# A change to a kernel

A Trainium2 kernel in Tile. Each change is traced through the code before it is run; then its result is given, and at the end why.

## The inputs

From the reference program:

~~~python
D_MODEL = 1024
BATCH = 1
SEQ = 256
DEPTH = 1
HEAD_DIM = 64
DSA_GROUPS = ((128, 1), (512, 4), (2048, 16))
DSA_HEADS_PER_GROUP = 4
DSA_HEADS = DSA_HEADS_PER_GROUP * len(DSA_GROUPS)
MOBA_HEADS = 8
MOBA_BLOCK = 256
MOBA_TOPK = 3
MOBA_Q_CHUNK = 64
D_FF = ((8 * D_MODEL // 3 + 127) // 128) * 128
DSA_WIDTH = DSA_HEADS * HEAD_DIM
MOBA_WIDTH = MOBA_HEADS * HEAD_DIM
DSA_OUT = DSA_HEADS_PER_GROUP * HEAD_DIM
IN_WIDTH = 3 * DSA_WIDTH + 3 * MOBA_WIDTH + 2 * D_MODEL
EPS = 1e-6
NEG = -1e30
f32 = jnp.float32
MLA_HEADS = 8
MLA_NOPE_DIM = 64
MLA_ROPE_DIM = 32
MLA_QK_DIM = MLA_NOPE_DIM + MLA_ROPE_DIM
MLA_V_DIM = 64
MLA_WIDTH = MLA_HEADS * MLA_V_DIM
MLA_Q_RANK = 384
MLA_KV_RANK = 256
ROPE_THETA = 10000.0
Q_BLOCK = 128
GLA_HEADS = 4
GLA_DV = D_MODEL // 2
GLA_DK = GLA_DV // 2
GLA_HEAD_K = GLA_DK // GLA_HEADS
GLA_HEAD_V = GLA_DV // GLA_HEADS
GLA_GATE_RANK = 16
GLA_GATE_TAU = 16.0
GLA_CHUNK = 64
D_FF_2 = -(-8 * D_MODEL // (3 * 256)) * 256
def setup_inputs(seed=0):
    out = dict(first_inputs(seed))
    for name, value in second_inputs(seed + 1).items():
        if name != "x":
            out[name + "_2"] = value
    return out
def setup_inputs(seed=0):
    import zlib
    import numpy as np
    out = dict(_drawn_inputs(seed))
    spreads = {}
    factors = {'norm_ffn1': 4.603,
     'norm_mix': 5.305,
     'norm_ffn2': 5.871,
     'ln_mix_2': 3.692,
     'mla_norm_cq_2': 8.0,
     'mla_norm_ckv_2': 8.0,
     'gla_b_gate_2': 4.179,
     'gla_norm_2': 8.0,
     'ln_ffn_2': 12.385,
     'final_norm_2': 8.064}
    for name, (base, spread) in spreads.items():
        noise = np.random.default_rng([zlib.crc32(name.encode()), seed]).standard_normal(out[name].shape)
        drawn = base * np.exp(spread * noise) if base else spread * noise
        out[name] = __import__('jax').numpy.asarray(drawn.astype(out[name].dtype))
    for name, factor in factors.items():
        out[name] = (out[name] * factor).astype(out[name].dtype)
    return out
~~~

## The kernel

This version passes the check below. Parts that the changes do not touch are left out, as marked.

~~~python
import math
from contextlib import ExitStack
import numpy as np
import concourse.bass as bass
import concourse.tile as tile
from concourse import mybir
from concourse._compat import with_exitstack
import concourse._compat as _compat
def _warn_once_fixed(msg, *args, **kwargs):
    kwargs.pop("level", None)
_compat.warn_once_per_call_stack = _warn_once_fixed
_compat.log.warn_once_per_call_stack = _warn_once_fixed
# ... lines 13 to 21 left out
OP = mybir.AluOpType
AX = mybir.AxisListType
P = 128
S = 256
D = 1024
DFF = 2816
BIG = 1e30
EPS = 1e-6
RAW_BUFS = 4
HL_BUFS = 10
HL_LAG = 2
SLOTS = 34
# ... lines 34 to 48 stand in the diff
         "b": (6.283203125, -1.7814338207244873e-05, -3.4824552130885422e-09)}
INV_FREQ = (1.0, 0.5623413324356079, 0.3162277638912201, 0.17782793939113617, 0.10000000149011612,
            0.05623412877321243, 0.03162277862429619, 0.017782794311642647, 0.009999999776482582,
            0.005623413249850273, 0.003162277862429619, 0.0017782794311642647,
            0.0010000000474974513, 0.000562341301701963, 0.0003162277862429619,
            0.00017782794020604342)
class WeightStream:
    def __init__(self, nc, raw_pool, hl_pool):
        self.nc, self.raw_pool, self.hl_pool = nc, raw_pool, hl_pool
        self.raws, self.subs, self.index = [], [], {}
        self.raw_tile, self.split_tile = {}, {}
        self.ndma = self.nsplit = self.ndone = 0
        self.hold = False
    def add(self, key, w, k0, nk, c0, ncol, kbase=0, raw=2048):
        per = 1
        while per * 2 * ncol <= 1024:
            per *= 2
        chunk = max(per, raw // (per * ncol) * per)
        for r0 in range(0, nk, chunk):
            rn = min(chunk, nk - r0)
            self.raws.append((w, k0 + r0, rn, c0, ncol))
            for s0 in range(r0, r0 + rn, per):
                n = min(per, r0 + rn - s0)
                for k in range(n):
                    self.index[key, kbase + s0 + k] = (len(self.subs), k)
                self.subs.append((len(self.raws) - 1, s0 - r0, n, s0 + n == r0 + rn))
    def pump(self, upto=None):
        while True:
# ... lines 77 to 87 left out
    def _dma(self, i):
        w, k0, nk, c0, ncol = self.raws[i]
        t = self.raw_pool.tile([P, nk, ncol], F32, name=f"wr{i}", tag="wr", bufs=RAW_BUFS)
        src = w[k0 * P:(k0 + nk) * P, c0:c0 + ncol].rearrange("(a p) c -> p a c", p=P)
        self.nc.sync.dma_start(t, src)
        self.raw_tile[i] = t
    def _split(self, i):
# ... lines 95 to 99 left out
        self.nc.scalar.activation(hi, raw, AF.Copy)
        self.nc.vector.tensor_tensor(lo, raw, hi.bitcast(F32), op=OP.subtract)
        self.split_tile[i] = (hi, lo)
        if last:
            del self.raw_tile[r]
# ... lines 105 to 108 left out
    def free(self, key, k):
        i, j = self.index[key, k]
        if j == self.subs[i][2] - 1:
            assert i == self.ndone, (key, k, i, self.ndone)
            del self.split_tile[i]
# ... lines 114 to 122 left out
def tile_hybrid_mla_gla(ctx: ExitStack, tc: tile.TileContext, a, out, stop=None):
    nc = tc.nc
    consts = ctx.enter_context(tc.tile_pool(name="consts", bufs=1))
# ... lines 126 to 135 left out
    def slot(shape, dt=F32):
        return slots.tile(shape, dt, name=nm("s"), tag="s", bufs=SLOTS)
    def tiny(n, dt=F32):
        return small.tile([P, n], dt, name=nm("t"), tag="t", bufs=24, padded_shape=[P, 16])
    def bank(tag):
        return psum.tile([P, 512], F32, name=nm("p"), tag=tag,
                         bufs={"gu": 3, "acc": 5}[tag])
    def mm3(acc, xh, xl, wh, wl, start, stop):
        nc.tensor.matmul(acc, xh, wh, start=start, stop=False)
        nc.tensor.matmul(acc, xh, wl, start=False, stop=False)
        nc.tensor.matmul(acc, xl, wh, start=False, stop=stop)
    ws = WeightStream(nc, raw_pool, hl_pool)
    w = {k: (v[0] if len(v.shape) == 3 else v) for k, v in a.items()}
    FFC = [(c, min(512, DFF - c)) for c in range(0, DFF, 512)]
    def plan_ffn(g, u, d, first=False):
        nchunk = len(FFC)
        def down(c):
            c0, wd = FFC[c]
            ws.add(d, w[d], c0 // P, wd // P, 0, D, c0 // P)
        for c, (c0, wd) in enumerate(FFC):
            for m in (g, u):
                if first and c == 0 and m == g:
                    for k, n in ((0, 2), (2, 2), (4, 4)):
                        ws.add((m, c), w[m], k, n, c0, wd, k)
                else:
                    ws.add((m, c), w[m], 0, 8, c0, wd)
# ... lines 162 to 164 left out
    def plan_a(name, c0, wd):
        ws.add((name, c0), w[name], 0, w[name].shape[0] // P, c0, wd)
    def plan_rows(name):
        ws.add(name, w[name], 0, w[name].shape[0] // P, 0, w[name].shape[1])
    def plan_halves(*names):
        for name in names:
            for n in range(2):
                ws.add((name, n), w[name], 0, w[name].shape[0] // P, n * 512, 512)
    plan_ffn("ffn1_gate", "ffn1_up", "ffn1_down", True)
    QA, KA, VA, QB, KB, VB, GA = 0, 768, 1536, 2304, 2816, 3328, 3840
    for c0, wd in ((VA, 512), (VB, 512), (VA + 512, 256),
                   (QB, 512), (KB, 512), (QA, 512), (QA + 512, 256), (KA, 512), (KA + 512, 256),
                   (GA, 512), (GA + 512, 512), (GA + 1024, 512), (GA + 1536, 512)):
        plan_a("w_in", c0, wd)
# ... lines 179 to 182 left out
    for c0, wd in ((CQ, 384), (GV, 512), (GLR, 272), (GLR + 272, 256), (GQK, 512),
                   (CKV, 288)):
        plan_a("w_in_2", c0, wd)
# ... lines 186 to 188 left out
    for c0, wd in ((GA2, 512), (GA2 + 512, 512), (GA2 + 1024, 512), (GA2 + 1536, 512)):
        plan_a("w_in_2", c0, wd)
    plan_halves("gla_w_o_2", "mla_w_o_2")
    plan_rows("w_out_2")
    plan_ffn("ffn_w_gate_2", "ffn_w_up_2", "ffn_w_down_2")
    x = [consts.tile([P, D], F32, name=f"x{t}") for t in range(2)]
    GROWS = [("norm_ffn1", 8), ("norm_mix", 8), ("norm_ffn2", 8), ("norm_final", 8), ("ln_mix_2", 8),
             ("ln_ffn_2", 8), ("mla_norm_cq_2", 3), ("mla_norm_ckv_2", 2), ("gla_norm_2", 1),
             ("gla_b_gate_2", 2)]
    grow = consts.tile([P, P], F32, name="grow")
    nc.scalar.preload_act_table_set("silu_and_others")
    dist_i = consts.tile([P, P], I32, name="dist_i")
    nc.gpsimd.iota(dist_i, pattern=[[-1, P]], base=0, channel_multiplier=1)
    ident = consts.tile([P, P], F32, name="ident")
    nc.vector.tensor_scalar(ident, dist_i, 0.0, None, op0=OP.is_equal)
    mhalf = consts.tile([P, 8], F32, name="mhalf")
    nc.vector.memset(mhalf, -0.5)
    goff, r = {}, 0
    for name, n in GROWS:
        src = a[name].rearrange("o (r c) -> (o r) c", c=P) if len(a[name].shape) == 2 else \
            a[name].rearrange("(r c) -> r c", c=P)
        (nc.scalar if r == 0 else nc.gpsimd).dma_start(grow[r:r + n, :], src)
        goff[name] = r
        r += n
    NG = r
    for n in range(2):
        nc.sync.dma_start(x[0][:, n * 512:(n + 1) * 512], a["x"][0, 0:P, n * 512:(n + 1) * 512])
    ws.pump(0)
    posi = consts.tile([P, 2], I32, name="posi")
    nc.gpsimd.dma_start(posi, a["positions_2"].rearrange("o (t p) -> p (o t)", p=P))
    wg2 = consts.tile([16, S], F32, name="wg2")
    nc.gpsimd.dma_start(wg2, w["gla_w_gate2_2"])
    gain0 = consts.tile([P, 8], F32, name="gain0")
    gains = consts.tile([P, NG], F32, name="gains")
    def load_gains(dst, n):
        p = bank("acc")
        nc.tensor.transpose(p[:, 0:n], grow[0:n, :], ident[0:n, 0:n])
        nc.vector.tensor_copy(dst, p[:, 0:n])
    def rstd_of(ss, n, width=1):
        ms, r = tiny(width), tiny(width)
        nc.gpsimd.tensor_scalar(ms, ss, 1.0 / n, EPS, op0=OP.mult, op1=OP.add)
        nc.gpsimd.tensor_tensor(r, ms, mhalf[:, 0:width], op=OP.pow)
        return r
    def norm_stat(xt, n):
        junk = [slot([P, 512]) for _ in range((n + 511) // 512)]
        ss = tiny(2)
        if n <= 512:
            nc.scalar.activation(junk[0][:, :n], xt, AF.Square, accum_out=ss[:, 0:1])
            return rstd_of(ss[:, 0:1], n)
        for h in range(2):
            nc.scalar.activation(junk[h], xt[:, h * 512:(h + 1) * 512], AF.Square,
                                 accum_out=ss[:, h:h + 1])
        tot = tiny(1)
        nc.gpsimd.tensor_tensor(tot, ss[:, 0:1], ss[:, 1:2], op=OP.add)
        return rstd_of(tot, n)
    class FT:
        def __init__(self, nk):
            self.hi = [slot([P, 2, S], F32R) for _ in range((nk + 1) // 2)]
            self.lo = [slot([P, 2, S], F32R) for _ in range((nk + 1) // 2)]
        def h(self, k, t=None):
            v = self.hi[k // 2][:, k % 2, :]
            return v if t is None else v[:, t * P:(t + 1) * P]
        def l(self, k, t=None):
            v = self.lo[k // 2][:, k % 2, :]
            return v if t is None else v[:, t * P:(t + 1) * P]
    def put(parts, pump=None):
        srcs = []
        for ft, k0, n, t, p, gain in parts:
            src = p[:, :n * P].rearrange("p (a c) -> p a c", c=P)
            if gain is not None:
                g = slot([P, n, P])
                nc.vector.tensor_tensor(g, src, gain.unsqueeze(2).to_broadcast([P, n, P]), op=OP.mult)
                src = g
            srcs.append(src)
        for i, ((ft, k0, n, t, p, gain), src) in enumerate(zip(parts, srcs)):
            prs = [(src[:, j:min(n, j + 2), :], ft.hi[(k0 + j) // 2], ft.lo[(k0 + j) // 2], min(2, n - j))
                   for j in range(0, n, 2)]
            for s_, h_, l_, m in prs:
                nc.scalar.activation(h_[:, 0:m, t * P:(t + 1) * P], s_[:, 0:m, :], AF.Copy)
            for s_, h_, l_, m in prs:
                nc.vector.tensor_tensor(l_[:, 0:m, t * P:(t + 1) * P], s_[:, 0:m, :],
                                        h_[:, 0:m, t * P:(t + 1) * P].bitcast(F32), op=OP.subtract)
            if pump:
                ws.pump(pump[i])
    def xpose(ft, t, src, gain, tag, pump=None):
        parts = []
        for half in range(2):
            p = bank(tag)
            for j in range(4):
                c = (half * 4 + j) * P
                nc.tensor.transpose(p[:, j * P:(j + 1) * P], src[:, c:c + P], ident)
            parts.append((ft, half * 4, 4, t, p, gain[:, half * 4:half * 4 + 4]))
        put(parts, pump)
    def ffn(g, u, d, xT, rstd, pend, finish, startup=False, mid=None):
# ... lines 283 to 285 left out
        def evac_g(c, t, p):
            s_ = slot([P, 512])
            nc.scalar.activation(s_[:, :FFC[c][1]], p[:, :FFC[c][1]], AF.Silu, scale=rstd[t])
            h[c, t] = s_
        def evac_u(c, t, p):
            s_ = h[c, t]
            wd = FFC[c][1]
            nc.vector.scalar_tensor_tensor(s_[:, :wd], p[:, :wd], rstd[t], s_[:, :wd],
                                           op0=OP.mult, op1=OP.mult)
        def part(m, c, t, p, ks):
            wd = FFC[c][1]
            for k in ks:
                wh, wl = ws.get((m, c), k)
                mm3(p[:, :wd], xT.h(k, t), xT.l(k, t), wh, wl, k == 0, k == 7)
        def trans(c, t):
            if c not in hT:
                hT[c] = FT(FFC[c][1] // P)
            p = bank("acc")
            n = FFC[c][1] // P
            for j in range(n):
                nc.tensor.transpose(p[:, j * P:(j + 1) * P], h[c, t][:, j * P:(j + 1) * P], ident)
            put([(hT[c], 0, n, t, p, None)])
            del h[c, t]
        acc = [[None, None], [None, None]]
        def down(c, t, k, ns=(0, 1)):
            wh, wl = ws.get(d, k)
            kk = k - FFC[c][0] // P
            for n in ns:
                if acc[t][n] is None:
                    acc[t][n] = bank("acc")
                cs = slice(n * 512, (n + 1) * 512)
# ... lines 317 to 321 left out
        if startup:
            for m in (g, u):
                ps_ = [bank("gu"), bank("gu")]
                for k0 in range(0, 8, 2):
                    for t in range(2):
# ... lines 327 to 329 left out
                        if k0 == 6:
                            (evac_g if m == g else evac_u)(0, t, ps_[t])
                    free(m, 0, range(k0, k0 + 2))
        else:
            for t in range(2):
                for m in (g, u):
                    p = bank("gu")
# ... lines 337 to 343 left out
        for c in range(1, nch):
# ... lines 345 to 347 left out
            for m in (g, u):
                ps_ = [bank("gu"), bank("gu")]
                for k0 in range(0, 8, nk):
                    ks = range(k0, k0 + nk)
                    for t in range(2):
                        part(m, c, t, ps_[t], ks)
                        if k0 + nk == 8:
                            (evac_g if m == g else evac_u)(c, t, ps_[t])
                    free(m, c, ks)
                    if nk == 2 and m == g and k0 in (2, 6):
                        trans(c - 1, k0 // 4)
                if nk == 4:
                    trans(c - 1, 0 if m == g else 1)
# ... lines 361 to 366 left out
        ka = list(range(FFC[c - 1][0] // P, FFC[c][0] // P))
        kb = list(range(FFC[c][0] // P, DFF // P))
        for i, k in enumerate(ka):
            down(c - 1, 0, k)
            if i in (0, 2):
                trans(c, i // 2)
        for k in kb:
            down(c, 0, k)
        nx = finish(0, acc[0], (0, 1))
        for n in range(2):
            for i, k in enumerate(ka + kb):
                cc = c - 1 if i < len(ka) else c
                if n and i == len(ka):
# ... lines 380 to 390 left out
    def run_all(gen):
        for _ in gen:
            pass
    def weave(main, side, period):
        at, due = 0, period
        for n in main:
            at += n
            while at >= due:
                due += period * (next(side, None) or 1)
    def gemm_a(name, c0, wd, xT, evac):
        ps_ = [bank("gu"), bank("gu")]
        for k0 in range(0, 8, 2):
            for t in range(2):
                for k in (k0, k0 + 1):
                    wh, wl = ws.get((name, c0), k)
                    mm3(ps_[t][:, :wd], xT.h(k, t), xT.l(k, t), wh, wl, k == 0, k == 7)
                if t:
                    ws.free((name, c0), k0)
                    ws.free((name, c0), k0 + 1)
                if k0 == 6:
                    evac(t, ps_[t])
                yield 6 * wd
    def gemm_b(name, c0, wd, xT, evac):
        for i in range(wd // P):
            if i % 2 == 0:
                p = bank("gu")
            ap = p[:, (i % 2) * S:(i % 2 + 1) * S]
            cs = slice(i * P, (i + 1) * P)
            for k in range(8):
                wh, wl = ws.get((name, c0), k)
# ... lines 421 to 423 left out
                if i == wd // P - 1:
                    ws.free((name, c0), k)
                if k == 7 and i % 2:
                    evac(i // 2, p)
                if k % 4 == 3:
                    yield 12 * S
    def rows_bcast(rstd):
        r = slot([P, S])
        b = [slot([P, P]) for _ in range(2)]
        for t in range(2):
            nc.gpsimd.tensor_copy(b[t], rstd[t].to_broadcast([P, P]))
        def go():
            p = bank("acc")
            for t in range(2):
                nc.tensor.transpose(p[:, t * P:(t + 1) * P], b[t], ident)
# ... lines 439 to 488 stand in the diff
        nc.gpsimd.iota(di[:, P:384], pattern=[[-1, S]], base=P, channel_multiplier=1)
        df = slot([P, 384])
        nc.vector.tensor_copy(df, di)
        mask = consts.tile([P, 384], F32, name="d_mask")
        nc.vector.tensor_scalar(mask, df, 0.0, BIG, op0=OP.is_lt, op1=OP.mult)
        causal = consts.tile([P, 384], F32, name="d_causal")
        nc.vector.tensor_tensor(causal, df, mask, op=OP.add)
        res = []
        for gi, (window, dil) in enumerate(((128, 1), (512, 4), (2048, 16))):
            d = consts.tile([P, 384], F32, name=f"d_g{gi}")
            inv = slot([P, 384])
            if dil == 1:
                nc.vector.tensor_scalar(inv, df, float(window), BIG, op0=OP.is_gt, op1=OP.mult)
            else:
                m = slot([P, 384], I32)
                nc.vector.tensor_scalar(m, di, dil - 1, None, op0=OP.bitwise_and)
                nc.vector.tensor_scalar(inv, m, 0.0, BIG, op0=OP.is_gt, op1=OP.mult)
# ... lines 506 to 518 stand in the diff
            nc.tensor.transpose(p[:, j * P:(j + 1) * P], src[:, j * P:(j + 1) * P], ident)
        put([(ft, k0, n, t, p, gain)])
    st = {"xT": None, "rstd": [None, None]}
    def gain_of(name):
        return gains[:, goff[name]:goff[name] + 8]
    def new_xT(t):
        if t == 0:
            st["xT"], st["rstd"] = FT(8), [None, None]
    half_sums = {}
    def half_stat(t, ns):
        if t not in half_sums:
            half_sums[t] = tiny(2)
        ss = half_sums[t]
        for n in ns:
            nc.scalar.activation(slot([P, 512]), x[t][:, n * 512:(n + 1) * 512], AF.Square,
                                 accum_out=ss[:, n:n + 1])
        if 1 in ns:
            del half_sums[t]
            tot = tiny(1)
            nc.gpsimd.tensor_tensor(tot, ss[:, 0:1], ss[:, 1:2], op=OP.add)
            return rstd_of(tot, D)
    def resid(t, acc, scale, ns):
        for n in ns:
            xs = x[t][:, n * 512:(n + 1) * 512]
            if scale == 1.0:
                nc.vector.tensor_tensor(xs, acc[n], xs, op=OP.add)
            else:
                nc.vector.scalar_tensor_tensor(xs, acc[n], scale, xs, op0=OP.mult, op1=OP.add)
# ... lines 547 to 549 left out
    def gemm_first(chunks, xT, pend):
        for t in range(2):
            for i, (name, c0, wd, evac) in enumerate(chunks):
                p = bank("gu")
                for k in range(8):
                    if t == 0 and i == 1 and k == 4:
                        pend()
                    wh, wl = ws.get((name, c0), k)
                    mm3(p[:, :wd], xT.h(k, t), xT.l(k, t), wh, wl, k == 0, k == 7)
                    if t == 1:
                        ws.free((name, c0), k)
                evac(t, p)
    def scaled(dst, p, r):
        nc.scalar.activation(dst, p, AF.Copy, scale=r)
    def chain(*gens):
        for g in gens:
            yield from g
    class Gates:
        def __init__(self):
            self.g = [[[slot([P, 512]) for n in range(2)] for t in range(2)] for m in range(2)]
            self.raw, self.on = [], False
        def put(self, i, t, p, r):
            g_ = self.g[i // 2][t][i % 2]
            if self.on:
                nc.scalar.activation(g_, p, AF.Sigmoid, scale=r)
            else:
                scaled(g_, p, r)
                self.raw.append(g_)
        def turn(self):
            self.on = True
            for g_ in self.raw:
                nc.scalar.activation(g_, g_, AF.Sigmoid)
    def merge(gates, pairs, wout, nxt, side, period):
        mT = FT(8)
        g = gates.g
        def trans(t, n):
            trans_rows(mT, 4 * n, t, g[0][t][n], 4, "gu")
        def up(j, t, n):
            name, yT, nk, m = pairs[j]
            p = bank("gu")
            for k in range(nk):
                wh, wl = ws.get((name, n), k)
                mm3(p, yT.h(k, t), yT.l(k, t), wh, wl, k == 0, k == nk - 1)
                if t:
                    ws.free((name, n), k)
            nc.vector.tensor_tensor(g[m][t][n], p, g[m][t][n], op=OP.mult)
            if j:
                nc.vector.tensor_tensor(g[0][t][n], g[0][t][n], g[1][t][n], op=OP.add)
        def first():
            for n in range(2):
                for t in range(2):
                    up(0, t, n)
                    yield 3 * 512 * pairs[0][2]
        while not gates.on:
            next(side)
        weave(first(), side, period)
# ... lines 606 to 616 stand in the diff
            for k in range(8):
                wh, wl = ws.get(wout, k)
# ... lines 619 to 626 stand in the diff
                    ws.free(wout, k)
                    if k == 2 and nx:
                        nx()
            nx = nxt(t, acc)
        ws.resume()
        return nx
    def mixer1(xT, rstd, pend, nxt):
        va = [[slot([P, 512]), slot([P, 256])] for t in range(2)]
        vb = [slot([P, 512]) for t in range(2)]
        gemm_first((("w_in", VA, 512, lambda t, p: scaled(va[t][0], p, rstd[t])),
                    ("w_in", VB, 512, lambda t, p: scaled(vb[t], p, rstd[t]))), xT, pend)
# ... lines 638 to 640 left out
        Rb = R.unsqueeze(1).to_broadcast([P, 2, S])
        def qk(n, scale):
            tiles = [slot([P, 2, S]) for _ in range(n)]
            def evac(i, p):
                src = p.rearrange("p (a c) -> p a c", c=S)
                if scale:
                    nc.vector.scalar_tensor_tensor(tiles[i], src, scale, Rb, op0=OP.mult, op1=OP.mult)
                else:
                    nc.vector.tensor_tensor(tiles[i], src, Rb, op=OP.mult)
            def get(h):
                return tiles[h // 4][(h % 2) * 64:(h % 2) * 64 + 64, (h // 2) % 2, :]
            return evac, get
        eq, qb = qk(2, -0.125)
        run_all(gemm_b("w_in", QB, 512, xT, eq))
        ek, kb = qk(2, None)
# ... lines 656 to 699 stand in the diff
            return lambda i, p: e(i + n, p)
        def main1():
            yield from gemm_b("w_in", QA, 512, xT, eqa)
            yield from gemm_b("w_in", QA + 512, 256, xT, off(eqa, 2))
            yield from gemm_b("w_in", KA, 512, xT, eka)
            yield from gemm_b("w_in", KA + 512, 256, xT, off(eka, 2))
        gt = Gates()
        side = chain(moba(), dsa())
        weave(main1(), side, PER1)
        def main2():
            for i in range(4):
                yield from gemm_a("w_in", GA + 512 * i, 512, xT, lambda t, p: gt.put(i, t, p, rstd[t]))
        weave(main2(), side, PER2)
        return merge(gt, (("w_up_b", ybT, 4, 1), ("w_up_a", yaT, 2, 0)), "w_out", nxt, side, PER4)
    def rope_tables():
        c = RANGE
        iv = consts.tile([P, 16], F32, name="iv")
        for i, v in enumerate(INV_FREQ):
            nc.vector.memset(iv[:, i:i + 1], v)
        pf = consts.tile([P, 2], F32, name="posf")
        nc.vector.tensor_copy(pf, posi)
        def new():
            return consts.tile([P, 32], F32, name=nm("rp"))
        V = nc.vector
        def rint(dst, src, scale):
            V.tensor_scalar(dst, src, scale, MAGIC, op0=OP.mult, op1=OP.add)
            V.tensor_scalar(dst, dst, -MAGIC, None, op0=OP.add)
        def minus(r, src, k):
            V.scalar_tensor_tensor(r, src, -k, r, op0=OP.mult, op1=OP.add)
        r, n1, na, nb, n2, q = (new() for _ in range(6))
        for t in range(2):
            V.tensor_scalar(r[:, t * 16:(t + 1) * 16], iv, pf[:, t:t + 1], None, op0=OP.mult)
        rint(n1, r, 1.0 / (8192 * math.pi))
        rint(na, n1, 1.0 / 512)
        V.tensor_scalar(na, na, 512.0, None, op0=OP.mult)
        V.tensor_tensor(nb, n1, na, op=OP.subtract)
        minus(r, na, c["a"][0])
        minus(r, nb, c["a"][0])
        V.scalar_tensor_tensor(q, n1, -c["a"][1], r, op0=OP.mult, op1=OP.add)
# ... lines 739 to 743 left out
        V.tensor_scalar(q, n1, c["a"][3], None, op0=OP.mult)
# ... lines 745 to 747 left out
        V.tensor_tensor(r, r, q, op=OP.subtract)
        V.tensor_scalar(q, r, PI_IN, 2 * math.pi, op0=OP.is_gt, op1=OP.mult)
        V.tensor_tensor(r, r, q, op=OP.subtract)
        V.tensor_scalar(q, r, -PI_IN, 2 * math.pi, op0=OP.is_lt, op1=OP.mult)
        V.tensor_tensor(r, r, q, op=OP.add)
        V.scalar_tensor_tensor(q, r, -1.0, r, op0=OP.mult, op1=OP.max)
        V.tensor_scalar(q, q, -1.0, math.pi / 2, op0=OP.mult, op1=OP.add)
        cc = consts.tile([P, 2, 32], F32, name="rope_c")
        sn = consts.tile([P, 2, 32], F32, name="rope_s")
        r3, q3 = (v.rearrange("p (t c) -> p t c", c=16) for v in (r, q))
        for h in range(2):
            nc.scalar.activation(cc[:, :, h * 16:(h + 1) * 16], q3, AF.Sin)
            nc.scalar.activation(sn[:, :, h * 16:(h + 1) * 16], r3, AF.Sin, scale=(-1.0, 1.0)[h])
        return cc, sn
    def rope(v, t, n):
        cc, sn = tables
        cb = cc[:, t, :].unsqueeze(1).to_broadcast([P, n, 32])
        u1, u2 = slot([P, n, 32]), slot([P, n, 32])
        G = nc.gpsimd
        G.tensor_tensor(u1, v, cb, op=OP.mult)
        for h in range(2):
            o_, i_ = slice(h * 16, h * 16 + 16), slice(16 - h * 16, 32 - h * 16)
            G.tensor_tensor(u2[:, :, o_], v[:, :, i_],
                            sn[:, t, o_].unsqueeze(1).to_broadcast([P, n, 16]), op=OP.mult)
        G.tensor_tensor(v, u1, u2, op=OP.add)
    def gla_consts():
# ... lines 774 to 779 left out
        xf, up = slot([P, P]), slot([P, P])
        nc.vector.tensor_copy(xf, xx)
        nc.vector.tensor_scalar(up, dist_i, 0.0, None, op0=OP.is_lt)
        nc.vector.tensor_tensor(xf, xf, up, op=OP.mult)
        masks = {}
        for b in (2, 4, 8, 16, 32, 64, 128):
            m = consts.tile([P, P], U8, name=f"lm{b}")
# ... lines 787 to 789 left out
        for b in (64, 128):
            k = consts.tile([P, S], F32, name=f"keep{b}")
# ... lines 792 to 795 left out
    def mixer2(xT, rstd, pend, nxt):
        cq = [slot([P, 384]) for _ in range(2)]
        ckv = [slot([P, 288]) for _ in range(2)]
        glr = [tiny(16) for _ in range(2)]
        og = [slot([P, 512]) for _ in range(2)]
        def ev_lr(t, p):
            scaled(glr[t], p[:, :16], rstd[t])
            nc.scalar.activation(og[t][:, 0:256], p[:, 16:272], AF.Silu, scale=rstd[t])
        def ev_og(t, p):
            nc.scalar.activation(og[t][:, 256:512], p[:, :256], AF.Silu, scale=rstd[t])
        gv = [slot([P, 512]) for _ in range(2)]
# ... lines 807 to 809 left out
        Rb = R.unsqueeze(1).to_broadcast([P, 2, S])
# ... lines 811 to 813 left out
        gqk = [slot([P, 2, S]) for _ in range(2)]
        def ev_qk(i, p):
            src = p.rearrange("p (a c) -> p a c", c=S)
            nc.vector.scalar_tensor_tensor(gqk[i], src, (0.125, 1.0)[i], Rb, op0=OP.mult, op1=OP.mult)
        qt = [[slot([P, 4, 96]) for _ in range(2)] for _ in range(2)]
        kt = [[slot([P, 4, 96]) for _ in range(2)] for _ in range(2)]
        vm = [slot([P, 8, 64]) for _ in range(2)]
        qT = [slot([P, 2, S]) for _ in range(4)]
        kT = [slot([P, 2, S]) for _ in range(4)]
        def small_gemm(key, yT, nk, cs, evac, last):
            for t in range(2):
                p = bank("gu")
# ... lines 826 to 832 left out
                yield 3 * nk * n
        def mla_proj():
            yield from gemm_b("w_in_2", GQK, 512, xT, ev_qk)
            ready.add("gqk")
            for t in range(2):
                rq[t] = norm_stat(cq[t], 384)
                trans_rows(cqT, 0, t, cq[t], 3, gain=gains[:, goff["mla_norm_cq_2"]:][:, 0:3])
            yield from gemm_a("w_in_2", CKV, 288, xT, lambda t, p: scaled(ckv[t], p[:, :288], rstd[t]))
            for t in range(2):
                rkv[t] = norm_stat(ckv[t][:, 0:256], 256)
                rope(ckv[t][:, 256:288].unsqueeze(1), t, 1)
            for c in range(2):
# ... lines 845 to 847 left out
                yield from small_gemm(("mla_w_uq_2", 384 * c), cqT, 3, slice(0, 384), ev_q, True)
                trans_rows(ckvT, 0, c, ckv[c], 2, gain=gains[:, goff["mla_norm_ckv_2"]:][:, 0:2])
            for c in range(2):
                def ev_kv(t, p):
# ... lines 852 to 854 left out
                    nc.gpsimd.tensor_copy(kt[t][c][:, :, 64:96],
                                          ckv[t][:, 256:288].unsqueeze(1).to_broadcast([P, 4, 32]))
                yield from small_gemm("mla_w_ukv_2", ckvT, 2, slice(c * 512, (c + 1) * 512), ev_kv, c == 1)
        def mla_heads():
            while "mla" not in ready:
                yield
            for c in range(2):
                for src, dst, sc in ((qt, qT, -(96.0 ** -0.5)), (kt, kT, None)):
                    for t in range(2):
                        p = bank("acc")
                        for h in range(4):
                            nc.tensor.transpose(p[0:96, h * P:(h + 1) * P], src[t][c][:, h, :], ident)
                        for h2 in range(2):
                            d_ = dst[2 * c + h2][0:96, :, t * P:(t + 1) * P]
                            s_ = p[0:96, h2 * 256:(h2 + 1) * 256].rearrange("p (a c) -> p a c", c=P)
                            if sc:
                                nc.vector.tensor_scalar(d_, s_, sc, None, op0=OP.mult)
                            else:
# ... lines 873 to 890 stand in the diff
            bc_go()
            yield
            gT = slot([16, S])
            p = bank("acc")
            for t in range(2):
                nc.tensor.transpose(p[0:16, t * P:(t + 1) * P], glr[t], ident)
            nc.vector.tensor_copy(gT, p[0:16, 0:S])
            while "og" not in ready:
                yield
            nc.scalar.preload_act_table_set("natural_log_exp_and_others")
            yield
            p = bank("acc")
            for ct in range(2):
                nc.tensor.matmul(p[:, ct * S:(ct + 1) * S], wg2[:, ct * P:(ct + 1) * P], gT,
                                 start=True, stop=True)
            ab, mn = slot([P, 2, S]), slot([P, 2, S])
            for ct in range(2):
                b = gains[:, goff["gla_b_gate_2"] + ct:goff["gla_b_gate_2"] + ct + 1]
                z = p[:, ct * S:(ct + 1) * S]
                nc.scalar.activation(ab[:, ct, :], z, AF.Abs, bias=b)
                nc.vector.tensor_scalar(mn[:, ct, :], z, b, 0.0, op0=OP.add, op1=OP.min)
            nc.scalar.activation(ab, ab, AF.Exp, scale=-1.0)
            nc.scalar.activation(ab, ab, AF.Ln, bias=1.0)
            nc.vector.tensor_tensor(mn, mn, ab, op=OP.subtract)
            bc = {}
            for b in (128, 64):
                bc[b] = slot([P, 2, S])
                for ct in range(2):
                    nc.vector.tensor_tensor_scan(bc[b][:, ct, :], keep[b], mn[:, ct, :], 0.0,
                                                 op0=OP.mult, op1=OP.add)
            yield Y1
            gq, gk = gqk
            A = [slot([P, 2, 2, P]) for _ in range(2)]
            A01 = [slot([P, 2, P]) for _ in range(2)]
            levels = [1, 2, 4, 8, 16, 32, 64, 128, 256]
            X, E = {1: (gk, gq)}, {}
            def blk(v, b):
                return v.rearrange("p a (n b) -> p (a n) b", b=b)
            def dist(b):
                hb, n = b // 2, 512 // b
                E[b] = slot([P, 2, S])
                s3 = blk(bc[128 if b >= 128 else 64], b)
                c = hb if b == S else b
                nc.vector.tensor_tensor(blk(E[b], b)[:, :, 0:c], s3[:, :, 0:c],
                                        s3[:, :, hb - 1:hb].to_broadcast([P, n, c]), op=OP.subtract)
            def decay(b):
                hb, e3 = b // 2, blk(E[b], b)
                src = blk(bc[128], b) if b == S else e3
                nc.scalar.activation(e3[:, :, hb:b], src[:, :, hb:b], AF.Exp, scale=1.0 / 16)
                nc.scalar.activation(e3[:, :, 0:hb], e3[:, :, 0:hb], AF.Exp, scale=-1.0 / 16)
            def decayed(b):
                hb, e3 = b // 2, blk(E.pop(b), b)
                x_ = slot([P, 2, S])
                x3 = blk(x_, b)
                nc.vector.tensor_tensor(x3[:, :, 0:hb], blk(gk, b)[:, :, 0:hb], e3[:, :, 0:hb], op=OP.mult)
                nc.vector.tensor_tensor(x3[:, :, hb:b], blk(gq, b)[:, :, hb:b], e3[:, :, hb:b], op=OP.mult)
                X[b] = (x_, x_)
            def level_mm(X, Y, r, tiles):
                p = bank("acc").rearrange("p (h t c) -> p h t c", t=2, c=P)
                rs = slice(r * 64, r * 64 + 64)
                for h in range(2):
                    for n, (jt, it) in enumerate(tiles):
                        nc.tensor.matmul(p[:, h, n, :], X[rs, h, jt * P:(jt + 1) * P],
# ... lines 954 to 957 left out
            def take_level(b, ps_):
                for r, p in enumerate(ps_):
                    if b == S:
                        nc.vector.tensor_copy(A01[r], p[:, :, 0, :])
                    elif b == 1:
                        nc.vector.tensor_tensor(flat(A[r]), flat(p),
                                                ident.unsqueeze(1).to_broadcast([P, 4, P]), op=OP.mult)
                    else:
                        nc.vector.copy_predicated(flat(A[r]),
                                                  lmask[b].unsqueeze(1).to_broadcast([P, 4, P]), flat(p))
            n, ps_ = len(levels), {}
            for i in range(-2, n + 1):
                while i == 0 and "gqk" not in ready:
                    yield
                if 0 <= i < n:
                    b = levels[i]
                    tiles = ((0, 1),) if b == S else ((0, 0), (1, 1))
                    ps_[i] = [level_mm(*X[b], r, tiles) for r in range(2)]
                    del X[b]
# ... lines 977 to 980 left out
                if i >= 1:
                    take_level(levels[i - 1], ps_.pop(i - 1))
                if 1 <= i + 3 < n:
                    dist(levels[i + 3])
                yield YG if i < n else Y2
            o = [bank("acc"), bank("acc")]
            for h in range(4):
                c = slice(h * P, (h + 1) * P)
# ... lines 989 to 992 left out
            ys = []
            for t in range(2):
                ss = tiny(4)
# ... lines 996 to 1022 left out
        gt = Gates()
# ... lines 1024 to 1039 left out
        def f(t, acc, ns=(0, 1)):
# ... lines 1041 to 1068 left out
    d_mask, d_causal, d_dsa = dist
# ... lines 1070 to 1136 left out
~~~

## The check

Each version is built for the chip and then run in the instruction-level simulator with its race detector on. The run must end, and the outputs must be finite and agree with the reference within bounds. A version can fail by a data race, a semaphore race, a deadlock, NaN or inf, wrong values, a read of memory that it has not written, or a refusal by the build. The simulator fills memory that was never written with NaN and refuses most reads of bytes that still belong to an earlier tile. Tile gives a tile its slot at its first write; tiles of one tag take their slots in the order in which the code first writes them, while other ready work may be reordered; a deadlock over slots is found when the kernel is built.

## Change 1, to the kernel above

~~~diff
--- before.py
+++ after.py
@@ -34,15 +34,20 @@
 PER1 = 4600
 PER2 = 4600
 PER3 = 4300
+LAG1 = 2
+LAG2 = 4
+LAG3 = 2
+KA1 = 0
+KA2 = 1
 PER4 = 4600
-PER5 = 4600
-Y1 = 4
+PER5 = 5000
+Y1 = 1
 Y2 = 1
-Y3 = 4
+Y3 = 5
 Y4 = 2
 Y5 = 2
 Y6 = 2
-YG = 1.2
+YG = 1.3
 MAGIC = 12582912.0
 PI_IN = 3.1415925
 RANGE = {"a": (25736.0, -0.072967529296875, -1.4264136552810669e-05, 1.0195435606874526e-09),
@@ -439,50 +444,95 @@
             nc.scalar.activation(r, p[:, 0:S], AF.Copy)
         return r, go
     SPAN = ((0, P), (P, 3 * P))
-    def attention(heads, qT, kT, v, y, lsum, bias_of, group, lag):
-        n = len(heads)
-        sc, pt, mn = {}, {}, {}
-        for step in range(n + lag + 1):
-            i = step
-            if i < n:
-                h = heads[i]
-                b = bias_of(h)
-                p = bank("acc")
-                q, k = qT(h), kT(h)
-                nc.tensor.matmul(p[:, 0:P], q[:, 0:P], k[:, 0:P], start=True, stop=True)
-                nc.tensor.matmul(p[:, P:3 * P], q[:, P:S], k, start=True, stop=True)
-            i = step - 1
-            if 0 <= i < n and i % group == group - 1:
-                for j in range(i - group + 1, i + 1):
+    def attention(pairs, qT, kT, v, out, bias_of, group, lag, after_exp=None):
+        n = len(pairs)
+        sc, pt, mn, y = {}, {}, {}, [None]
+        def scores(i):
+            p = [bank("acc"), bank("acc")]
+            for t, (b0, b1) in enumerate(SPAN):
+                for a_, h in enumerate(pairs[i]):
+                    nc.tensor.matmul(p[a_][:, b0:b1], qT(h)[:, t * P:(t + 1) * P], kT(h)[:, 0:b1 - b0],
+                                     start=True, stop=True)
+            return p
+        def minima(i, ps_):
+            b = [bias_of(h) for h in pairs[i]]
+            sc[i], m = [slot([P, 384]) for _ in range(2)], tiny(4)
+            for t, (b0, b1) in enumerate(SPAN):
+                for a_ in range(2):
+                    c = slice(2 * a_ + t, 2 * a_ + t + 1)
+                    init = 3e38 if i % group == 0 else mn[i // group][:, c]
+                    nc.vector.tensor_tensor_reduce(sc[i][a_][:, b0:b1], ps_[a_][:, b0:b1], b[a_][:, b0:b1],
+                                                   1.0, init, OP.add, OP.min, m[:, c])
+            mn[i // group] = m
+        def softmax(g):
+            l, m = tiny(4 * group), mn.pop(g)
+            for j in range(group):
+                for a_ in range(2):
                     for t, (b0, b1) in enumerate(SPAN):
-                        nc.scalar.activation(sc[j][:, b0:b1], sc[j][:, b0:b1], AF.Exp,
-                                             bias=mn[i // group][t], scale=-1.0, accum_out=lsum(t, j))
-            i = step
-            if i < n:
-                s_ = slot([P, 384])
-                sc[i] = s_
-                m = [tiny(1), tiny(1)]
-                for t, (b0, b1) in enumerate(SPAN):
-                    init = 3e38 if i % group == 0 else mn[i // group][t]
-                    nc.vector.tensor_tensor_reduce(s_[:, b0:b1], p[:, b0:b1], b[:, b0:b1], 1.0, init,
-                                                   OP.add, OP.min, m[t])
-                mn[i // group] = m
-            i = step - lag
-            if 0 <= i < n:
+                        c = 2 * a_ + t
+                        s_ = sc[g * group + j][a_][:, b0:b1]
+                        nc.scalar.activation(s_, s_, AF.Exp, bias=m[:, c:c + 1], scale=-1.0,
+                                             accum_out=l[:, 4 * j + c:4 * j + c + 1])
+            for j in range(1, group):
+                nc.gpsimd.tensor_tensor(l[:, 0:4], l[:, 0:4], l[:, 4 * j:4 * j + 4], op=OP.add)
+            for j in range(group):
+                for a_ in range(2):
+                    for t, (b0, b1) in enumerate(SPAN):
+                        c = 2 * a_ + t
+                        s_ = sc[g * group + j][a_][:, b0:b1]
+                        nc.gpsimd.tensor_scalar(s_, s_, l[:, c:c + 1], None, op0=OP.divide)
+        def turned(i):
+            pt[i] = []
+            for a_ in range(2):
                 p = bank("acc")
                 for j in range(3):
-                    nc.tensor.transpose(p[:, j * P:(j + 1) * P], sc[i][:, j * P:(j + 1) * P], ident)
-                pt[i] = slot([P, 384])
-                nc.scalar.activation(pt[i], p[:, 0:384], AF.Copy)
-                del sc[i]
-            i = step - lag - 1
+                    nc.tensor.transpose(p[:, j * P:(j + 1) * P], sc[i][a_][:, j * P:(j + 1) * P], ident)
+                e = slot([P, 384])
+                nc.scalar.activation(e, p[:, 0:384], AF.Copy)
+                pt[i].append(e)
+            del sc[i]
+        def values(g):
+            if g % 2 == 0:
+                y[0] = bank("acc")
+            c0 = g % 2 * S
+            for i in range(g * group, (g + 1) * group):
+                st, sp = i == g * group, i == (g + 1) * group - 1
+                for t in range(2):
+                    for a_, h in enumerate(pairs[i]):
+                        nc.tensor.matmul(y[0][a_ * 64:a_ * 64 + 64, c0 + t * P:c0 + S], v(h, t),
+                                         pt[i][a_][:, t * S:S + t * P], start=st and t == 0,
+                                         stop=sp and t == 1)
+                del pt[i]
+            ys = y[0][:, c0:c0 + S]
+            nc.scalar.activation(out.h(g), ys, AF.Copy)
+            nc.vector.tensor_tensor(out.l(g), ys, out.h(g).bitcast(F32), op=OP.subtract)
+            if g % 2:
+                y[0] = None
+        for step in range(n + lag + 1):
+            i, some = step - 1, False
+            ps_ = None
+            if step < n:
+                ps_, some = scores(step), True
+            if 0 <= i < n and i % group == group - 1:
+                softmax(i // group)
+                some = True
+                if i == n - 1 and after_exp:
+                    after_exp()
+            if step < n:
+                minima(step, ps_)
+            del ps_
+            if some:
+                yield
+            i, some = step - lag, False
             if 0 <= i < n:
-                h, e = heads[i], pt.pop(i)
-                st, sp = i % group == 0, i % group == group - 1
-                nc.tensor.matmul(y(0, h), e[:, 0:P], v(h, 0), start=st, stop=sp)
-                nc.tensor.matmul(y(1, h), e[:, P:2 * P], v(h, 0), start=st, stop=False)
-                nc.tensor.matmul(y(1, h), e[:, 2 * P:384], v(h, 1), start=False, stop=sp)
-            yield
+                turned(i)
+                some = True
+            i -= 1
+            if 0 <= i < n and i % group == group - 1:
+                values(i // group)
+                some = True
+            if some:
+                yield
     def build_dist():
         di = slot([P, 384], I32)
         nc.gpsimd.iota(di[:, 0:P], pattern=[[-1, P]], base=0, channel_multiplier=1)
@@ -506,13 +556,6 @@
             nc.vector.tensor_tensor(d, causal, inv, op=OP.add)
             res.append(d)
         return mask, causal, res
-    def norm_y(y, lsum, nh, wd):
-        rl = tiny(nh)
-        nc.vector.reciprocal(rl, lsum)
-        o = slot([P, nh, wd])
-        nc.vector.tensor_tensor(o, y.rearrange("p (h d) -> p h d", d=wd),
-                                rl.unsqueeze(2).to_broadcast([P, nh, wd]), op=OP.mult)
-        return o.rearrange("p h d -> p (h d)")
     def trans_rows(ft, k0, t, src, n, tag="acc", gain=None):
         p = bank(tag)
         for j in range(n):
@@ -606,11 +649,10 @@
         run_all(side)
         up(1, 0, 0)
         up(1, 1, 0)
+        up(1, 0, 1)
         trans(0, 0)
-        up(1, 0, 1)
+        up(1, 1, 1)
         trans(1, 0)
-        up(1, 1, 1)
-        trans(0, 1)
         nx = None
         for t in range(2):
             acc = [bank("acc"), bank("acc")]
@@ -619,8 +661,8 @@
                 for n in range(2):
                     cs = slice(n * 512, (n + 1) * 512)
                     mm3(acc[n], mT.h(k, t), mT.l(k, t), wh[:, cs], wl[:, cs], k == 0, k == 7)
-                if t == 0 and k == 2:
-                    trans(1, 1)
+                if t == 0 and k in (KA1, KA2):
+                    trans(int(k == KA2), 1)
                 if t == 1:
                     if k == 4:
                         ws.pause()
@@ -656,44 +698,22 @@
         run_all(gemm_b("w_in", KB, 512, xT, ek))
         ybT, yaT = FT(4), FT(2)
         def moba():
-            y = [bank("acc"), bank("acc")]
-            ls = [tiny(8), tiny(8)]
             def bias_of(h):
                 b = slot([P, 384])
                 nc.gpsimd.tensor_scalar(b, d_causal, float(np.float32(2.0) ** np.float32(-(h + 1.0))),
                                         None, op0=OP.mult)
                 return b
-            yield from attention(list(range(8)), qb, kb, lambda h, t: vb[t][:, h * 64:h * 64 + 64],
-                                 lambda t, h: y[t][:, h * 64:h * 64 + 64],
-                                 lambda t, i: ls[t][:, i:i + 1], bias_of, 1, 2)
-            o = [norm_y(y[t], ls[t], 8, 64) for t in range(2)]
-            yield Y4
-            for t in range(2):
-                trans_rows(ybT, 0, t, o[t], 4)
-                yield
+            yield from attention([(h, h + 1) for h in range(0, 8, 2)], qb, kb,
+                                 lambda h, t: vb[t][:, h * 64:h * 64 + 64], ybT, bias_of, 1, LAG1)
         def dsa():
-            y = [bank("acc"), bank("acc")]
-            ls = [tiny(12), tiny(12)]
             def bias_of(h):
                 b = slot([P, 384])
                 sl = float(np.float32(2.0) ** np.float32(-8.0 * (h + 1.0) / 12))
                 nc.gpsimd.tensor_scalar(b, d_dsa[h // 4], sl, None, op0=OP.mult)
                 return b
-            order = [j + 4 * g for j in range(4) for g in range(3)]
-            yield from attention(order, qa, ka,
+            yield from attention([(j + 4 * g, j + 4 * g + 1) for j in (0, 2) for g in range(3)], qa, ka,
                                  lambda h, t: va[t][h // 8][:, (h % 8) * 64:(h % 8) * 64 + 64],
-                                 lambda t, h: y[t][:, (h % 4) * 64:(h % 4) * 64 + 64],
-                                 lambda t, i: ls[t][:, i:i + 1], bias_of, 3, 4)
-            gt.turn()
-            o = []
-            for t in range(2):
-                l4 = tiny(4)
-                nc.vector.tensor_reduce(l4, ls[t].rearrange("p (a b) -> p a b", b=3), axis=AX.X, op=OP.add)
-                o.append(norm_y(y[t][:, 0:256], l4, 4, 64))
-            yield Y6
-            for t in range(2):
-                trans_rows(yaT, 0, t, o[t], 2)
-                yield
+                                 yaT, bias_of, 3, LAG2, gt.turn)
         eqa, qa = qk(3, -0.125)
         eka, ka = qk(3, None)
         def off(e, n):
@@ -873,18 +893,9 @@
                                 nc.scalar.activation(d_, s_, AF.Copy)
                         yield
         def mla():
-            y = [bank("acc"), bank("acc")]
-            ls = [tiny(8), tiny(8)]
-            yield from attention(list(range(8)), lambda h: qT[h // 2][0:96, h % 2, :],
+            yield from attention([(h, h + 1) for h in range(0, 8, 2)], lambda h: qT[h // 2][0:96, h % 2, :],
                                  lambda h: kT[h // 2][0:96, h % 2, :], lambda h, t: vm[t][:, h, :],
-                                 lambda t, h: y[t][:, h * 64:h * 64 + 64],
-                                 lambda t, i: ls[t][:, i:i + 1], lambda h: d_mask, 1, 2)
-            gt.turn()
-            o = [norm_y(y[t], ls[t], 8, 64) for t in range(2)]
-            yield Y5
-            for t in range(2):
-                trans_rows(yaT, 0, t, o[t], 4)
-                yield
+                                 yaT, lambda h: d_mask, 1, LAG3, gt.turn)
         ready = set()
         yaT, ybT = FT(4), FT(4)
         def gla():
~~~

### Trace

1. The diff, hunk by hunk.
 - Constants: new `LAG1=2`, `LAG2=4`, `LAG3=2`, `KA1=0`, `KA2=1`. `PER5`, `Y1`, `Y3` and `YG` change. `PER1 = 4600` stays.
 - `attention`: works on pairs of heads. It uses two "acc" banks for scores, two "s" slots each for biases, scores and `pt`, `tiny(4)` and `tiny(4*group)`, one `y` bank per two groups, and direct writes to `out.h(g)` and `out.l(g)`. It has up to two yields per step.
 - `norm_y`: removed.
 - `merge`: the order of `up` and `trans` changes, with the last two `trans` calls at k = 0 and 1 for t = 0.
 - `moba`, `dsa`, `mla`: now call the pair form. `y`, `ls`, `norm_y`, `trans_rows` and the yields after them are gone.

2. Index check of `values`. `pt` columns 0:128 hold q0 against k0, 128:256 hold q1 against k0, and 256:384 hold q1 against k1. For t=0 the rhs is `[:, 0:256]` into `c0:c0+256`. For t=1 the rhs is 256:384 into `c0+128:c0+256`. The keys `v(h,t)` match. Head a_=1 writes partitions 64:128, so it lies in other quadrants than a_=0.
 Does the start of odd g hurt even g in the same bank? The Trainium skill (PSUM) says `first_mm` clears bits and not data, over the bank and the quadrants written. Group g-1 has already had its last matmul, so nothing of it is lost. Closed.

3. Softmax with group=3. For `c = 2*a_+t`, `m[:, c:c+1]` is a running minimum through pairs (0,1), (4,5), (8,9). `l[:, 4j+c]` reaches column 11 of a `tiny(12)` padded to 16. The sum over j lands in `l[:, 0:4]`, then the divide uses `l[:, c:c+1]`. All operands are SBUF, so GpSimd may read them. Output g=0 holds heads h%4 = 0,1 and g=1 holds 2,3, which are the two blocks of `yaT`. Closed by the index arithmetic.

4. Step order inside `attention`, group 3, lag 4, n 6. `softmax(0)` runs at step 3, `turned(0)` at step 4, `turned(2)` at step 6 and `values(0)` at step 7. `values(1)` has i=5 at step 10, the last trip of `range(11)`. No dictionary entry is read before it is set.

5. "acc" banks in `attention` (5 bufs). `y` holds one, `scores` takes two until `minima`, and `turned` takes two, each released by its Copy. The peak is three or so, as before with two `y` and one score bank. Closed.

6. `merge`. `trans(0,0)` follows `up(1,0,0)`; `trans(1,0)` follows `up(1,1,0)`. `trans(0,1)` and `trans(1,1)` come at k=0 and k=1 of t=0, after `up(1,0,1)` and `up(1,1,1)`. `mT` blocks 4..7 are first read at k=4. Closed.

7. The removed yields change when `dsa` starts. Question: does `side = chain(moba(), dsa())` reach the reads of `ka` before `main1` writes it? `weave` is static emission order: the j-th `next(side)` happens when `at >= 4600*j`, as long as each yield is bare.
 - `gemm_b` yields `12 * S` = 3072 at k=3 and k=7 of every i.
 - QA 512 has i=0..3, so yields 1-8. QA+512 has i=0,1, so yields 9-12. KA 512 gives yields 13-20, and KA+512 gives yields 21-24.
 - `if k == 7 and i % 2: evac(i // 2, p)` comes before the yield. `ka` tile 0 is written before yield 16, tile 1 before yield 20, tile 2 before yield 24.

8. Count of `moba` yields now, n=4, lag=2, group=1.
 - Steps 0 and 1: one each (total 2).
 - Step 2: scores, then `turned(0)`, two (4).
 - Step 3: scores, then `turned(1)` and `values(0)`, two (6).
 - Step 4: `softmax(3)`, then `turned(2)` and `values(1)`, two (8).
 - Step 5: `turned(3)` and `values(2)`, one (9).
 - Step 6: `values(3)`, one (10).
 So the 11th `next` finishes `moba` and runs `dsa` step 0.

9. `dsa` against `main1`.
 - Next 11 is due at 50600, met at yield 17 (52224). It runs `scores(0)` on heads 0,1: `kT(h)` is `tiles[h // 4]` = tile 0, written before yield 16. Good.
 - Next 12 is due at 55200, met at yield 18 (55296). It runs `scores(1)` on `pairs[1]` = (4,5): `ka(4)` is `tiles[1]`. Its only write, `evac(1)`, is emitted before yield 20 (61440), two yields later.
 - Next 13 is due at 59800, again met at yield 20 (61440). It runs `scores(2)` on heads 8,9 with `tiles[2]`, whose write comes before yield 24.
 Tile 1 of `qa` was written before yield 8, so only the `ka` operand is missing.

10. Check of this count on the passing code. Old `attention` yielded once per step, 11 times for n=8. Next 12 returned `Y4` = 2, and two bare yields followed. The due values for nexts 12, 13, 14 and 15 are 55200, 64400, 69000 and 73600. Next 15 starts `dsa`, and 73600 is met only at yield 24 (73728), when all of `ka` is written. The count agrees with a passing kernel and shows the margin that has gone.

11. Can a guard save the new read? `dsa` has no `ready` test, unlike `mla_heads` with `while "mla" not in ready: yield`. Tile orders accesses by the order in which the code issues them, so a matmul issued before the write has no producer to wait for. The read comes first, and the later `evac` becomes a write after a read. Tile 1 has no slot at that point, since its first write has not been issued. The matmul therefore reads bytes nobody wrote under that name.

12. Remaining places. `gt.turn` in `mixer1` is evaluated inside a generator that runs after `gt = Gates()`. In `mixer2` the start of `mla` depends on lines left out. "s" slots in `dsa`: at step 5 the ten `sc`, two bias and two `pt` slots, with 8 of `xT`, 4 of `va` and 4 of `ybT`, make 30 of 34, leaving 4 for gates. That margin is tight, but it is met later than step 9.

13. Weighing. The read of `ka` tile 1 by `dsa` step 1 is certain, since emission order is fixed in Python and needs no timing. Slot pressure is only possible and comes later. The forecast is a read of never-written memory; whether the builder already objects to the tile without a slot is not settled by the printed lines.

Verdict before the run: it reads memory that it has not written, or goes out of bounds (chance of passing: 4 in 100).

### Result

The version was refused by the build.

~~~text
AssertionError: tensor_scalar on nc.gpsimd: op0=divide and op1=bypass must each be one of bypass, add, subtract, mult, max, min, is_equal, is_gt, is_ge, is_le, is_lt, the Pool engine's TENSOR_SCALAR op set (neuron-cc: NCC_IXCG966 "Instruction engine check failed (Pool)"; a bit-vector op pair is a Vector-engine-only form there, NCC_IBIR766). not_equal and the bit-vector ops run on nc.vector.tensor_scalar; divide, pow, mod and abs_max on neither engine's tensor_scalar
  line 609, in chain: yield from g
  line 706, in moba: yield from attention([(h, h + 1) for h in range(0, 8, 2)], qb, kb,
  line 517, in attention: softmax(i // group)
  line 483, in softmax: nc.gpsimd.tensor_scalar(s_, s_, l[:, c:c + 1], None, op0=OP.divide)
~~~

## Trying a fix

The message refuses `op0=divide` in a GpSimd `tensor_scalar`, reached from `moba` at line 706 through `attention` at 517 to `softmax` at 483. Change 1 added that line; no other printed line asks for divide. The repair must apply 1/l before `turned` reads `sc`, with operations that GpSimd takes: VectorE inverts the four sums once, then GpSimd multiplies by broadcast columns.

Tracing stopped inside `moba`, so the early read of steps 9 to 11 was never reached and is still there. Next 12 falls at yield 18, but `ka` tile 1 is written before yield 20 and tile 2 before yield 24. Removing the yields behind `moba` exposed it. `dsa` therefore needs a guard that opens after the last `ka` write; unlike a longer pause, it survives retuning of the periods.

~~~diff
--- before.py
+++ after.py
@@ -476,4 +476,5 @@
             for j in range(1, group):
                 nc.gpsimd.tensor_tensor(l[:, 0:4], l[:, 0:4], l[:, 4 * j:4 * j + 4], op=OP.add)
+            nc.vector.reciprocal(l[:, 0:4], l[:, 0:4])
             for j in range(group):
                 for a_ in range(2):
@@ -481,5 +482,5 @@
                         c = 2 * a_ + t
                         s_ = sc[g * group + j][a_][:, b0:b1]
-                        nc.gpsimd.tensor_scalar(s_, s_, l[:, c:c + 1], None, op0=OP.divide)
+                        nc.gpsimd.tensor_tensor(s_, s_, l[:, c:c + 1].to_broadcast([P, b1 - b0]), op=OP.mult)
         def turned(i):
             pt[i] = []
@@ -712,4 +713,6 @@
                 nc.gpsimd.tensor_scalar(b, d_dsa[h // 4], sl, None, op0=OP.mult)
                 return b
+            while not ka_done:
+                yield
             yield from attention([(j + 4 * g, j + 4 * g + 1) for j in (0, 2) for g in range(3)], qa, ka,
                                  lambda h, t: va[t][h // 8][:, (h % 8) * 64:(h % 8) * 64 + 64],
@@ -717,4 +720,8 @@
         eqa, qa = qk(3, -0.125)
         eka, ka = qk(3, None)
+        ka_done = []
+        def last_k(i, p):
+            eka(i + 2, p)
+            ka_done.append(i)
         def off(e, n):
             return lambda i, p: e(i + n, p)
@@ -723,5 +730,5 @@
             yield from gemm_b("w_in", QA + 512, 256, xT, off(eqa, 2))
             yield from gemm_b("w_in", KA, 512, xT, eka)
-            yield from gemm_b("w_in", KA + 512, 256, xT, off(eka, 2))
+            yield from gemm_b("w_in", KA + 512, 256, xT, last_k)
         gt = Gates()
         side = chain(moba(), dsa())
~~~

Multiply and reciprocal replace the refused divide, and the operands stay in SBUF. The guard opens at yield 24, where next 16, due at 73600, runs `dsa` step 0 with all of `ka` written. Its eleventh trip then falls at yield 15 of `main2`: 8 `xT`, 4 `va`, 4 `ybT`, 3 gates and 14 attention slots make 33 of 34. The larger risk is slot or bank pressure in the left-out lines of `mixer2`; passing is moderately likely. Chance of passing: 70 in 100.

The patched version passed the check.

The run confirms that the reciprocal and multiply are accepted and that the whole patch passes in the simulator; it was not run on a chip. The patch cures the refusal for the check, and the direct writes into `out` stay. The guard was not tested alone, so the early `ka` read rests on the count. It waits for all three tiles although step 0 needs only tile 0, so `dsa` starts at the last yield of `main1`, as step 10 counts for the passing kernel. The count of 33 slots belongs to the eleventh `next` of `dsa`, which runs its step 7, and not to the eleventh pass of its loop.

## Why change 1 failed

An operation has to be legal for the instruction form on the engine that runs it; operands in a memory that the engine can read are not enough. The rule comes from the message and is tested while Python traces the kernel. Before the change `norm_y` kept clear of it: `nc.vector.reciprocal(rl, lsum)`, then a VectorE `tensor_tensor` with `OP.mult`.

On a chip. The build refuses this version, so no program exists and nothing reaches a chip.

The trace in hindsight. Step 3 went wrong. It took up the divide and let it through with "All operands are SBUF, so GpSimd may read them". That tests memory, not whether the operation is legal. The printed code gave a hint: `rstd_of` uses tensor_scalar only for mult and add and moves pow to a tensor_tensor with `mhalf`, while no printed line of the passing kernel divides in a tensor_scalar.

Steps 7 to 11 found a second fault, the read of `ka` tile 1 at the 12th `next(side)`, and their count holds. No run shows its outcome: the build stopped earlier, and the patched version waits on `while not ka_done:`. Step 13 called that read certain and ranked it first, although `softmax(0)` of `moba` is emitted ten `next` calls sooner.

Step 8's tally is right: its step 4 still has two yields, since `softmax(3)` sets `some` although no scores are left, and `turned(2)` and `values(1)` set it again.

To carry over. When a change adds an operation to an instruction, check that operation against the op set of that instruction form on the engine that runs it, not only the operand's memory; by the message, VectorE's `tensor_scalar` does not take divide or pow either; a passing kernel that routes pow through tensor_tensor is a hint.
